# A change to a kernel

A Trainium2 kernel in Tile for eight cores. Each change is traced through the code before it is run; then its result is given, and at the end why.

## The inputs

From the reference program:

~~~python
D_MODEL = 1024
BATCH = 1
SEQ = 1024
DEPTH = 2
DIFF_HEADS = 4
DIFF_QK_DIM = 32
DIFF_V_DIM = 2 * DIFF_QK_DIM
ATTN_BLOCK = 128
DIL_HEADS = 6
DIL_HEAD_DIM = 64
DIL_PATTERNS = ((128, 1), (512, 4), (2048, 16))
DIL_BLOCK = 128
SSD_HEADS = 6
SSD_HEAD_DIM = 64
SSD_GROUPS = 2
SSD_HEADS_PER_GROUP = SSD_HEADS // SSD_GROUPS
SSD_STATE = 128
SSD_CONV = 4
SSD_CHUNK = 128
SSD_INNER = SSD_HEADS * SSD_HEAD_DIM
SSD_XBC = SSD_INNER + 2 * SSD_GROUPS * SSD_STATE
DIFF_WIDTH = DIFF_HEADS * DIFF_V_DIM
DIL_WIDTH = DIL_HEADS * DIL_HEAD_DIM
MIX_WIDTH = DIFF_WIDTH + DIL_WIDTH + SSD_INNER
IN_SIZES = (DIFF_HEADS * 2 * DIFF_QK_DIM, DIFF_HEADS * 2 * DIFF_QK_DIM, DIFF_WIDTH,
            DIL_WIDTH, DIL_WIDTH, DIL_WIDTH,
            SSD_INNER, SSD_XBC, SSD_HEADS)
IN_WIDTH = sum(IN_SIZES)
IN_OFFSETS = tuple(sum(IN_SIZES[:i + 1]) for i in range(len(IN_SIZES) - 1))
D_FF = 2816
FFN_CONV = 3
ROPE_THETA = 10000.0
NORM_EPS = 1e-6
~~~

The reference program's inputs, by name, type and shape, before any split over the cores:

~~~text
x: bfloat16 [1, 1024, 1024]
pre_mix_norm: bfloat16 [2, 1024]
w_in: bfloat16 [2, 1024, 3206]
diff_lambda: bfloat16 [2, 4, 32]
diff_head_norm: bfloat16 [2, 64]
ssd_conv_w: bfloat16 [2, 4, 896]
ssd_conv_b: bfloat16 [2, 896]
ssd_dt_bias: bfloat16 [2, 6]
ssd_A_log: bfloat16 [2, 6]
ssd_D: bfloat16 [2, 6]
ssd_norm: bfloat16 [2, 384]
w_out: bfloat16 [2, 1024, 1024]
post_mix_norm: bfloat16 [2, 1024]
pre_ffn_norm: bfloat16 [2, 1024]
ffn_up: bfloat16 [2, 1024, 5632]
ffn_conv_w: bfloat16 [2, 3, 5632]
ffn_conv_b: bfloat16 [2, 5632]
ffn_down: bfloat16 [2, 2816, 1024]
post_ffn_norm: bfloat16 [2, 1024]
~~~

## The kernel

This version passes the check below.

~~~python
import math
from contextlib import ExitStack
import numpy as np
import ml_dtypes
import concourse.bass as bass
from concourse import mybir
from concourse.libnrt import PhysicalAddress, get_dma_mask_from_physical, logical_to_physical_core_id
BF = mybir.dt.bfloat16
HF = mybir.dt.float16
F32 = mybir.dt.float32
A = mybir.AluOpType
F = mybir.ActivationFunctionType
X = mybir.AxisListType.X
PSUM = bass.MemoryType.PSUM
GROUPS = [list(range(8))]
D = 1024
S = 1024
DFF = 2816
FC = 352
FT = (128, 128, 96)
NEG = -1.0e30
EPS = 1e-6
bf16 = ml_dtypes.bfloat16
DBG = None
def input_shard_spec():
    return {"x": (None, ("core_a", "core_b", "hbm"), None)}
def _tables():
    r = np.arange(128)
    pos = np.arange(S, dtype=np.float64)
    tabs = np.zeros((2, 128, 2, S))
    qsc = np.zeros((2, 128, 1))
    perm = np.zeros((2, 128, 128))
    for t in range(2):
        half = 16 if t == 0 else 32
        inv = np.exp(-math.log(10000.0) * np.arange(half) / half)
        d = r % (2 * half)
        ang = pos[None, :] * inv[d % half][:, None]
        c, s = np.cos(ang), np.sin(ang)
        s = np.where((d < half)[:, None], -s, s)
        scale = (2 * half) ** -0.5
        valid = np.ones(128) if t else ((r < 32) | (r >= 96)).astype(np.float64)
        qsc[t, :, 0] = scale * valid
        tabs[t, :, 0] = c
        tabs[t, :, 1] = s
        perm[t, r ^ half, r] = 1.0
    def mult(dist, t):
        if t == 0:
            return (dist >= 0).astype(np.int64)
        c = ((dist <= 128).astype(np.int64) + ((dist % 4 == 0) & (dist <= 512)) + ((dist % 16 == 0) & (dist <= 2048)))
        return np.where(dist >= 0, c, 0)
    j = np.arange(S)
    maskq = np.zeros((2, 128, S))
    for t in range(2):
        cq = mult(7 * 128 + r[:, None] - j[None, :], t)
        maskq[t] = np.where(cq > 0, np.log(np.maximum(cq, 1)), NEG)
    eye = np.eye(128)
    sq = np.stack([(r[:, None] <= r[None, :]).astype(np.float64), eye], axis=1)
    fsq = np.stack([(r[:, None] <= r[None, :]), (r[:, None] > r[None, :]), np.ones((128, 128))], axis=1)
    sel = np.zeros((8, 80))
    for c in range(8):
        for a in range(8):
            for b in range(8):
                sel[c, a * 8 + b] = float(a < b < c)
            sel[c, 64 + a] = 0.0 if a < c else NEG
            sel[c, 72 + a] = float(a == c - 1)
    return dict(
        tabs=tabs.astype(np.float16), perm=perm.astype(np.float16), maskq=maskq.astype(np.float32), qsc=qsc.astype(np.float32),
        sq=sq.astype(bf16), eye=eye.astype(np.float16), fsq=fsq.astype(np.float32), sel=sel.astype(np.float32),
    )
def kernel(tc, ins, outs):
    nc = tc.nc
    T = {k: nc.inline_tensor(v, name=f"const_{k}") for k, v in _tables().items()}
    pid = nc.sync.partition_id()
    typ = nc.sync.snap(pid // 4)
    SYNC = mybir.DependencyInfo(mybir.DependencyClass.Sync, mybir.DependencyReason.DATA)
    NOSYNC = mybir.DependencyInfo(mybir.DependencyClass.NoSync, mybir.DependencyReason.DATA)
    def dbg(name, ap):
        if DBG is not None:
            DBG(tc, name, ap)
    def after(inst, *prev, info=SYNC):
        for p_ in prev:
            tc.add_manual_dep(inst.ins, p_.ins.name, info, reason="order")
    class Tables:
        cur = None
        load = None
        used = []
    def table(name):
        i = nc.scalar.preload_act_table_set(name)
        after(i, *Tables.used, info=NOSYNC)
        if Tables.load is not None:
            after(i, Tables.load, info=NOSYNC)
        Tables.load, Tables.used = i, []
    def act(out, in_, func, **kw):
        i = nc.scalar.activation(out, in_, func, **kw)
        if func in (F.Exp, F.Ln, F.Silu):
            after(i, Tables.load, info=NOSYNC)
            Tables.used.append(i)
        return i
    EXPSET, SILUSET = "natural_log_exp_and_others", "silu_and_others"
    with ExitStack() as es:
        cp = es.enter_context(tc.tile_pool(name="cp", bufs=1))
        wp = es.enter_context(tc.tile_pool(name="wp", bufs=1))
        hpool = es.enter_context(tc.tile_pool(name="hp", bufs=1))
        sp = es.enter_context(tc.tile_pool(name="sp", bufs=2))
        psum = {}
        nphase = [0]
        def phase(nb):
            if "st" in psum:
                psum["st"].close()
            st = psum["st"] = ExitStack()
            i_ = nphase[0]
            nphase[0] += 1
            psum["b"] = st.enter_context(tc.tile_pool(name=f"pb{i_}", bufs=nb, space=PSUM, reuse_waits="tile"))
            psum["s"] = st.enter_context(tc.tile_pool(name=f"ps{i_}", bufs=8 - 2 * nb, space=PSUM, reuse_waits="tile"))
        phase(2)
        def warm(n, width=128):
            pw = small([128, width])
            for _ in range(n):
                nc.tensor.matmul(pw[:], lhsT=ident, rhs=ident[:, 0:width], start=True, stop=True)
        def big(shape=(128, 1024), dt=F32):
            return psum["b"].tile(list(shape), dt, tag="big", name="big")
        def small(shape, dt=F32):
            return psum["s"].tile(list(shape), dt, tag="sm", name="sm")
        def lnexp(ss, n, cols, tag):
            ln = sp.tile([128, cols], F32, name=f"ln_{tag}")
            act(ln[:], ss, F.Ln, bias=eps[:], scale=1.0 / n)
            rs = sp.tile([128, cols], F32, name=f"rs_{tag}")
            act(rs[:], ln[:], F.Exp, scale=-0.5)
            return rs
        xin = cp.tile([128, D], BF, name="xin")
        nc.sync.dma_start(out=xin[:], in_=ins["x"][0])
        grow = cp.tile([128, 128], BF, name="grow")
        nc.vector.memset(grow[:], 0.0)
        table(EXPSET)
        eye = cp.tile([128, 128], HF, name="eye")
        nc.scalar.dma_start(out=eye[:], in_=T["eye"][:])
        ident = eye[:]
        sq = cp.tile([128, 2, 128], BF, name="sq")
        nc.scalar.dma_start(out=sq[:], in_=T["sq"][:])
        causT, identb = (sq[:, i, :] for i in range(2))
        crow = cp.tile([128, 128], BF, name="crow")
        nc.vector.memset(crow[:], 0.0)
        nc.sync.dma_start(out=grow[0:16, :], in_=ins["pre_mix_norm"][:, :].rearrange("l (a b) -> (l a) b", b=128))
        nc.sync.dma_start(out=grow[16:32, :], in_=ins["pre_ffn_norm"][:, :].rearrange("l (a b) -> (l a) b", b=128))
        nc.sync.dma_start(out=crow[0:56, :], in_=ins["ssd_conv_w"].rearrange("l c (a b) -> (l c a) b", b=128))
        eps = cp.tile([128, 1], F32, name="eps")
        nc.vector.memset(eps[:], EPS)
        one = cp.tile([128, 1], F32, name="one")
        nc.vector.memset(one[:], 1.0)
        gpt = small([128, 32], BF)
        nc.tensor.transpose(gpt[:], grow[0:32, :], identb[0:32, 0:32])
        gT = cp.tile([128, 32], F32, name="gT")
        nc.vector.tensor_copy(gT[:], gpt[:])
        W = [dict(), dict()]
        def load_qkv(l, which, *gate):
            if "qkv" not in W[l]:
                W[l]["qkv"] = wp.tile([128, 8, 3, 2, 64], BF, name="wqkv")
            w = W[l]["qkv"]
            src = ins["w_in"][l]
            for i, (d0, e0, e1) in enumerate(((0, 256, 64), (256, 384, 64), (512, 512, 64))):
                if i not in which:
                    continue
                offa = nc.sync.snap(pid * 64 + d0 + typ * (e0 + pid * e1))
                offb = nc.sync.snap(offa + typ * 64)
                for q, o in enumerate((offa, offb)):
                    after(nc.sync.dma_start(out=w[:, :, i, q, :], in_=src[:, bass.ds(o, 64)].rearrange("(k p) c -> p k c", p=128)), *gate)
        def load_ssd(l, *gate):
            w = wp.tile([128, 8, 1286], BF, name="wssd")
            for c0, c1 in ((384, 1286), (0, 384)):
                after(nc.sync.dma_start(out=w[:, :, c0:c1], in_=ins["w_in"][l][:, 1920 + c0:1920 + c1].rearrange("(k p) c -> p k c", p=128)), *gate)
            W[l]["ssd"] = w
        def load_out(l, *gate):
            w = wp.tile([128, 8, 1024], BF, name="wout")
            for h in range(2):
                after(nc.sync.dma_start(out=w[:, 4 * h:4 * h + 4, :], in_=ins["w_out"][l, 512 * h:512 * h + 512].rearrange("(k p) c -> p k c", p=128)), *gate)
            W[l]["out"] = w
        def load_up(l, *gate):
            w = wp.tile([128, 8, 2, FC], BF, name="wup")
            for gv in range(2):
                o = nc.sync.snap(pid * FC + gv * DFF)
                after(nc.sync.dma_start(out=w[:, :, gv, :], in_=ins["ffn_up"][l][:, bass.ds(o, FC)].rearrange("(k p) c -> p k c", p=128)), *gate)
            W[l]["up"] = w
        def load_down(l, fp, *gate):
            w = fp.tile([128, 8, 3, 1024], BF, name="wdown")
            for j in range(3):
                n = FT[j]
                after(nc.sync.dma_start(out=w[:n, :, j, :], in_=ins["ffn_down"][l].rearrange("(r c) d -> c r d", r=8)[j * 128:j * 128 + n]), *gate)
            W[l]["down"] = w
        load_qkv(0, (0, 1))
        x = cp.tile([128, D], F32, name="x")
        xb = cp.tile([128, D], BF, name="xin")
        def sumsq(src_halves, tag):
            ss = sp.tile([128, 2], F32, name=f"ss_{tag}")
            for h, s_ in enumerate(src_halves):
                jk = sp.tile([128, 512], BF, name="junk")
                nc.scalar.activation(jk[:], s_, F.Square, accum_out=ss[:, h:h + 1])
            tot = sp.tile([128, 1], F32, name=f"sst_{tag}")
            nc.vector.tensor_add(tot[:], ss[:, 0:1], ss[:, 1:2])
            return tot
        last_h = [None]
        def make_h(ss, goff, xsrc):
            rs = lnexp(ss[:], D, 1, "h")
            xn = sp.tile([128, D], HF, name="xnorm", bufs=1)
            hts = []
            tiles = [hpool.tile([128, 8, 2, 128], HF, name=f"HT{i}") for i in range(4)]
            with tc.collective(replica_groups=GROUPS, shared_outs=[t[:] for t in tiles], sems=4) as cc:
                incs = []
                for h in range(2):
                    c = slice(512 * h, 512 * h + 512)
                    nc.vector.tensor_scalar(xn[:, c], xsrc[:, c], rs[:], None, op0=A.mult)
                    pt = small([128, 4, 128], HF)
                    for k in range(4):
                        nc.tensor.transpose(pt[:, k, :], xn[:, (4 * h + k) * 128:(4 * h + k + 1) * 128], ident)
                    ht = hpool.tile([128, 4, 128], HF, name=f"hT{h}")
                    last_h[0] = nc.vector.tensor_mul(ht[:], pt[:], gT[:, goff + 4 * h:goff + 4 * h + 4].unsqueeze(2).broadcast_to([128, 4, 128]))
                    hts.append(ht)
                    for i in (2 * h, 2 * h + 1):
                        incs.append(cc.remote_dma_broadcast_einops(
                            tiles[i][:].rearrange("p r k t -> p r (k t)"),
                            ht[:, 2 * (i % 2):2 * (i % 2) + 2, :].rearrange("p k t -> p (k t)"),
                            remote_sem=cc.sems[i], repeat="R p f -> S p R f"))
                for i in range(4):
                    cc.wait_inc(cc.sems[i], incs[i], acquire=[tiles[i][:]])
                trig = cc.last_trigger
            return hts, tiles, trig
        def allgather(pool, src, n, name, dt=BF):
            t = pool.tile([128, 8, n], dt, name=name)
            with tc.collective(replica_groups=GROUPS, shared_outs=[t[:]], sems=1) as cc:
                inc = cc.remote_dma_broadcast_einops(t[:], src, remote_sem=cc.sems[0], repeat="R p f -> S p R f")
                cc.wait_inc(cc.sems[0], inc, acquire=[t[:]])
                trig = cc.last_trigger
            return t, trig
        def post_norm(pm, gain, last=False):
            ss = sp.tile([128, 2], F32, name="ss_a")
            mg = hpool.tile([128, D], F32, name="mg")
            tot = sp.tile([128, 1], F32, name="sst_a")
            for h in range(2):
                jk = sp.tile([128, 512], BF, name="junk")
                nc.scalar.activation(jk[:], pm[h][:], F.Square, accum_out=ss[:, h:h + 1])
            nc.vector.tensor_mul(mg[:, 0:512], pm[0][:], gain[:, 0:512])
            nc.vector.tensor_add(tot[:], ss[:, 0:1], ss[:, 1:2])
            nc.vector.tensor_mul(mg[:, 512:1024], pm[1][:], gain[:, 512:1024])
            rs = lnexp(tot[:], D, 1, "p")
            ss = sp.tile([128, 2], F32, name="ss_b")
            for h in range(2):
                c = slice(512 * h, 512 * h + 512)
                dst = xb if last else x
                nc.vector.scalar_tensor_tensor(dst[:, c], mg[:, c], rs[:], x[:, c], op0=A.mult, op1=A.add)
                if not last:
                    jk = sp.tile([128, 512], BF, name="junk")
                    nc.scalar.activation(jk[:], x[:, c], F.Square, accum_out=ss[:, h:h + 1])
            if last:
                return None
            tot = sp.tile([128, 1], F32, name="sst_b")
            nc.vector.tensor_add(tot[:], ss[:, 0:1], ss[:, 1:2])
            return tot
        ss = sumsq([xin[:, 0:512], xin[:, 512:1024]], "b")
        H0 = make_h(ss, 0, xin)
        nc.vector.tensor_copy(x[:], xin[:])
        h0 = last_h[0]
        gate0 = [h0]
        def load(dst, src, *gate):
            after(nc.sync.dma_start(out=dst, in_=src), *(gate or gate0))
        qsc = cp.tile([128, 1], F32, name="qsc")
        load(qsc[:], T["qsc"][bass.ds(typ, 1)].rearrange("o p b -> (o p) b"))
        perm = cp.tile([128, 128], HF, name="perm")
        load(perm[:], T["perm"][bass.ds(typ, 1)].rearrange("o p b -> (o p) b"))
        load_qkv(0, (2,), h0)
        tabs = cp.tile([128, 2, S], HF, name="tabs")
        load(tabs[:], T["tabs"][bass.ds(typ, 1)].rearrange("o p a b -> (o p) a b"))
        maskq = cp.tile([128, S], F32, name="maskq")
        load(maskq[:], T["maskq"][bass.ds(typ, 1)].rearrange("o p b -> (o p) b"))
        load_ssd(0, h0)
        brow = cp.tile([1, 2, 896], BF, name="brow")
        load(brow[:], ins["ssd_conv_b"][:, :].unsqueeze(0))
        sel = cp.tile([128, 80], F32, name="sel")
        load(sel[:], T["sel"][bass.ds(pid, 1)].rearrange("o b -> (o b)").partition_broadcast(128))
        fsq = cp.tile([128, 3, 128], F32, name="fsq")
        load(fsq[:], T["fsq"][:])
        ones65 = cp.tile([128, 128], HF, name="ones65")
        nc.vector.memset(ones65[:], 1.0)
        cpt = small([128, 56], BF)
        nc.tensor.transpose(cpt[:], crow[0:56, :], identb[0:56, 0:56])
        cT = cp.tile([128, 56], F32, name="cT")
        nc.vector.tensor_copy(cT[:], cpt[:])
        def bcast(name, ap, n, dt=BF):
            t = cp.tile([128, n], dt, name=name)
            load(t[:], ap.partition_broadcast(128))
            return t
        P = [dict(), dict()]
        def load_params(l):
            p = P[l]
            p["dtb"] = bcast(f"dtb{l}", ins["ssd_dt_bias"][l], 6)
            p["al"] = bcast(f"alog{l}", ins["ssd_A_log"][l], 6)
            p["D"] = bcast(f"ssdD{l}", ins["ssd_D"][l], 6)
            p["ssdn"] = bcast(f"ssdn{l}", ins["ssd_norm"][l], 384)
            p["dh"] = bcast(f"dhn{l}", ins["diff_head_norm"][l], 64)
            p["lm"] = bcast(f"lam{l}", ins["diff_lambda"][l].rearrange("a b -> (a b)"), 128)
        def load_norms(l):
            p = P[l]
            p["pmn"] = bcast(f"pmn{l}", ins["post_mix_norm"][l], D)
            p["pfn"] = bcast(f"pfn{l}", ins["post_ffn_norm"][l], D)
            fr = p["fr"] = cp.tile([4, 2, FC], BF, name=f"frow{l}")
            for gv in range(2):
                o = nc.sync.snap(pid * FC + gv * DFF)
                load(fr[0:3, gv, :], ins["ffn_conv_w"][l][:, bass.ds(o, FC)])
                load(fr[3:4, gv, :], ins["ffn_conv_b"][l:l + 1, bass.ds(o, FC)])
        def derive_mix(l):
            p = P[l]
            li = 0.8 - 0.6 * math.exp(-0.3 * l)
            lp = cp.tile([128, 2, 32], F32, name=f"lp{l}")
            lv = p["lm"][:].rearrange("p (a b c) -> p a b c", a=2, b=2)
            nc.vector.tensor_mul(lp[:], lv[:, :, 0, :], lv[:, :, 1, :])
            ls = cp.tile([128, 2], F32, name=f"ls{l}")
            nc.vector.reduce_sum(ls[:], lp[:], axis=X)
            p["dhn"] = cp.tile([128, 64], F32, name=f"dhg{l}")
            nc.vector.tensor_scalar_mul(p["dhn"][:], p["dh"][:], 1.0 - li)
            ea = cp.tile([128, 6], F32, name=f"ea{l}")
            le = cp.tile([128, 2], F32, name=f"le{l}")
            p["A"] = cp.tile([128, 6], F32, name=f"A{l}")
            p["nlam"] = cp.tile([128, 1], F32, name=f"nlam{l}")
            def exps():
                act(ea[:], p["al"][:], F.Exp)
                act(le[:], ls[:], F.Exp)
            def fin_A():
                nc.vector.tensor_scalar_mul(p["A"][:], ea[:], -1.0)
            def fin_lam():
                nc.vector.scalar_tensor_tensor(p["nlam"][:], le[:, 0:1], -1.0, le[:, 1:2], op0=A.mult, op1=A.add)
                nc.vector.tensor_scalar_add(p["nlam"][:], p["nlam"][:], -li)
            return exps, fin_A, fin_lam
        def derive_ffn(l):
            p = P[l]
            fr = p["fr"]
            pt = small([128, 6, 4], BF)
            t = cp.tile([128, 6, 4], F32, name=f"fT{l}")
            for gv in range(2):
                for j in range(3):
                    n = FT[j]
                    nc.tensor.transpose(pt[:n, 3 * gv + j, :], fr[:, gv, 128 * j:128 * j + n], identb[0:4, 0:4])
            nc.vector.tensor_copy(t[:, 0:6:3, :], pt[:, 0:6:3, :])
            nc.vector.tensor_copy(t[:, 1:6:3, :], pt[:, 1:6:3, :])
            nc.vector.tensor_copy(t[:96, 2:6:3, :], pt[:96, 2:6:3, :])
            p["fT"] = t
        diags = [None, None]
        def make_diags(l, *gate):
            dg = cp.tile([128, 4, 7, 128], HF, name="cdiag")
            for m in range(7):
                w4 = cT[:, 28 * l + m:28 * l + 28:7]
                i_ = nc.gpsimd.tensor_mul(dg[:, :, m, :], ident.unsqueeze(1).broadcast_to([128, 4, 128]), w4.unsqueeze(2).broadcast_to([128, 4, 128]))
                after(i_, *gate)
            diags[l] = dg
        make_diags(0)
        load_params(0)
        for l in range(2):
            p, w = P[l], W[l]
            if l == 0:
                hts, HT, trig_h = H0
            else:
                hts, HT, trig_h = make_h(ss, 8, x)
                warm(5)
            if l == 1:
                table(SILUSET)
            mxs = ExitStack()
            mp = mxs.enter_context(tc.tile_pool(name=f"mx{l}", bufs=1, reuse_waits="tile"))
            order = tc.manual_schedule(engines={mybir.EngineType.PE, mybir.EngineType.Activation, mybir.EngineType.DVE})
            order.__enter__()
            wq, wssd = w["qkv"], w["ssd"]
            raw = [mp.tile([128, S], HF, name=f"PT{i}", bufs=2)[:] for i in range(2)]
            qk = [mp.tile([128, S], HF, name=f"qk{i}") for i in range(2)]
            QT, KT = qk
            pqk = []
            mneg = mp.tile([128, 8, 2], F32, name="mneg")
            den = mp.tile([128, 8, 2], F32, name="den")
            osrc = mp.tile([128, 8, 128], HF, name="osrc")
            V = mp.tile([128, 8, 128], HF, name="V")
            def proj_qk(c, mid=None):
                pq = big((128, 2, 512))
                for k in range(8):
                    if k == 4 and mid is not None:
                        mid()
                    for i in range(2):
                        nc.tensor.matmul(pq[:, i, :], lhsT=wq[:, k, i].rearrange("p a b -> p (a b)"), rhs=HT[k // 2][:, 4 * c:4 * c + 4, k % 2, :], start=(k == 0), stop=(k == 7), skip_group_check=True)
                pqk.append(pq)
                cs = slice(512 * c, 512 * c + 512)
                nc.scalar.activation(raw[0][:, cs], pq[:, 0, :], F.Copy, scale=qsc[:])
                nc.scalar.activation(raw[1][:, cs], pq[:, 1, :], F.Copy)
            def rope(c):
                cs = slice(512 * c, 512 * c + 512)
                for i in range(2):
                    pw = small([128, 512])
                    nc.tensor.matmul(pw[:], lhsT=perm[:], rhs=raw[i][:, cs], start=True, stop=True)
                    t1 = mp.tile([128, 512], HF, name="ropet1", bufs=2)
                    nc.vector.tensor_mul(t1[:], raw[i][:, cs], tabs[:, 0, cs])
                    t2 = mp.tile([128, 512], HF, name="ropet2", bufs=2)
                    nc.vector.tensor_mul(t2[:], pw[:], tabs[:, 1, cs])
                    nc.vector.tensor_add(qk[i][:, cs], t1[:], t2[:])
            def proj_v(t0, t1, pv=None, c0=None):
                if pv is None:
                    pv, c0 = small([128, 4, 128]), t0
                for t in range(t0, t1):
                    for k in range(8):
                        nc.tensor.matmul(pv[:, t - c0, :], lhsT=HT[k // 2][:, t, k % 2, :], rhs=wq[:, k, 2].rearrange("p a b -> p (a b)"), start=(k == 0), stop=(k == 7))
                return pv, c0
            def evac_v(pv, c0):
                nc.scalar.activation(V[:, c0:c0 + 4, :], pv[:], F.Copy)
            Pq, PTs, Sc = {}, {}, {}
            def score_mm(qb):
                n = (qb + 1) * 128
                if n <= 512:
                    b = big((128, 2, 512))
                    pss = [b[:, 0, :], b[:, 1, :]]
                else:
                    pss = [big()[:, :], big()[:, :]]
                for k0 in range(0, n, 512):
                    kn = min(512, n - k0)
                    for a in range(2):
                        nc.tensor.matmul(pss[a][:, k0:k0 + kn], lhsT=QT[64 * a:64 * a + 64, qb * 128:qb * 128 + 128], rhs=KT[64 * a:64 * a + 64, k0:k0 + kn], start=True, stop=True)
                sc = mp.tile([128, 2, S if qb > 1 else 128 * (qb + 1)], F32, name="sc" if qb > 1 else f"sc{qb}", bufs=2 if qb > 1 else 1)
                Sc[qb] = (sc, pss)
            def score_max(qb, a):
                n = (qb + 1) * 128
                sc, pss = Sc[qb]
                nc.vector.tensor_tensor_reduce(out=sc[:, a, :n], in0=pss[a][:, :n], in1=maskq[:, (7 - qb) * 128:], scale=-1.0, scalar=-NEG, op0=A.add, op1=A.min, accum_out=mneg[:, qb, a:a + 1])
            def score(qb):
                score_mm(qb)
                score_max(qb, 0)
                score_max(qb, 1)
            def expo(qb, a=None):
                n = (qb + 1) * 128
                if a in (0, None):
                    Pq[qb] = mp.tile([128, 2, S], HF, name="pq", bufs=3)
                sc, pq = Sc[qb][0], Pq[qb]
                for a_ in ((0, 1) if a is None else (a,)):
                    act(pq[:, a_, :n], sc[:, a_, :n], F.Exp, scale=-1.0, bias=mneg[:, qb, a_:a_ + 1], accum_out=den[:, qb, a_:a_ + 1])
            def trans(qb):
                pq = Pq.pop(qb)
                nb = qb + 1
                PTs[qb] = []
                if qb < 4:
                    pt = small([128, 2, nb, 128], HF)
                    PT = mp.tile([128, 2, nb, 128], HF, name="PT1", bufs=2)
                    for a in range(2):
                        for kb in range(nb):
                            nc.tensor.transpose(pt[:, a, kb, :], pq[:, a, kb * 128:kb * 128 + 128], ident)
                        PTs[qb].append(PT[:, a])
                    nc.scalar.activation(PT[:], pt[:], F.Copy)
                    return
                for a in range(2):
                    pt = small([128, nb, 128], HF)
                    PT = mp.tile([128, nb, 128], HF, name=f"PT{a}", bufs=2)
                    for kb in range(nb):
                        nc.tensor.transpose(pt[:, kb, :], pq[:, a, kb * 128:kb * 128 + 128], ident)
                    if a == 0:
                        nc.scalar.activation(PT[:], pt[:], F.Copy)
                    else:
                        nc.vector.tensor_copy(PT[:], pt[:])
                    PTs[qb].append(PT[:])
            def av(qb):
                PT = PTs.pop(qb)
                rd = sp.tile([128, 2, 1], F32, name="rden")
                nc.vector.reciprocal(rd[:], den[:, qb, :].unsqueeze(2))
                po = small([128, 2, 64])
                for a in range(2):
                    for kb in range(qb + 1):
                        nc.tensor.matmul(po[:, a, :], lhsT=PT[a][:, kb, :], rhs=V[:, kb, 64 * a:64 * a + 64], start=(kb == 0), stop=(kb == qb))
                nc.vector.tensor_mul(osrc[:, qb, :].rearrange("p (a d) -> p a d", a=2), po[:], rd[:].broadcast_to([128, 2, 64]))
            def mt(shape, dt_, name):
                return mp.tile(list(shape), dt_, name=name)
            xs = mt([128, 7, 132], HF, "xs")
            siz = mt([128, 384], HF, "siz")
            dtx = mt([128, 6], F32, "dtx")
            cvs = mt([128, 7, 128], HF, "cvs")
            xn = mt([128, 5, 128], HF, "xn")
            xh = xn[:, 0:3, :].rearrange("p a (b c) -> p (a b) c", b=2)
            dt, a_, nab, edt, ldt, tot_ = (mt([128, 6], F32, n_) for n_ in ("dt", "a_", "nab", "edt", "ldt", "tot"))
            ag = mt([128, 6, 128], HF, "ag")
            eac = mt([128, 12], F32, "eac")
            st8 = mt([128, 396], BF, "st8")
            xdt = mt([128, 6, 64], HF, "xdt")
            yd = mt([128, 6, 64], F32, "yd")
            G = mt([128, 6, 128], BF, "G")
            R = {}
            def ssd_proj(mid=None):
                hs = mt([128, 7, 3], HF, "hs")
                for m0, m1 in ((0, 4), (4, 7)):
                    px = small([128, 4, 128])
                    for m in range(m0, m1):
                        for k in range(8):
                            nc.tensor.matmul(px[:, m - m0, :], lhsT=wssd[:, k, 384 + m * 128:384 + (m + 1) * 128], rhs=hts[k // 4][:, k % 4, :], start=(k == 0), stop=(k == 7))
                    nc.vector.tensor_copy(hs[:, m0:m1, :], px[:, 0:m1 - m0, 125:128])
                    nc.scalar.activation(xs[:, m0:m1, 3:131], px[:, 0:m1 - m0, :], F.Copy)
                    if m0 == 0 and mid is not None:
                        mid()
                R["halo"], R["trig"] = allgather(mp, hs[:].rearrange("p a b -> p (a b)"), 21, "halo", HF)
            def ssd_pz():
                pz = R["pz"] = small([128, 390])
                for k in range(8):
                    nc.tensor.matmul(pz[:, 0:384], lhsT=hts[k // 4][:, k % 4, :], rhs=wssd[:, k, 0:384], start=(k == 0), stop=(k == 7))
                for k in range(8):
                    nc.tensor.matmul(pz[:, 384:390], lhsT=hts[k // 4][:, k % 4, :], rhs=wssd[:, k, 1280:1286], start=(k == 0), stop=(k == 7))
                nc.vector.tensor_add(dtx[:], pz[:, 384:390], p["dtb"][:])
                nc.vector.scalar_tensor_tensor(nab[:], dtx[:], -1.0, dtx[:], op0=A.mult, op1=A.min)
            def ssd_siz():
                act(siz[:], R["pz"][:, 0:384], F.Silu)
            def ssd_halo():
                hpd = mt([128, 21, 8], F32, "hpd")
                nc.vector.tensor_mul(hpd[:], R["halo"][:].rearrange("p r f -> p f r"), sel[:, 72:80].unsqueeze(1).broadcast_to([128, 21, 8]))
                with nc.allow_low_precision("one nonzero term"):
                    nc.vector.reduce_sum(xs[:, :, 0:3], hpd[:].rearrange("p (a b) r -> p a b r", a=7), axis=X)
            def ssd_conv(mid=None):
                R["mix"] = derive_mix(l)
                pcv = [small([128, 4, 128]) for _ in range(2)]
                for m in range(7):
                    if m == 2 and mid is not None:
                        mid()
                    nc.tensor.matmul(pcv[m // 4][:, m % 4, :], lhsT=brow[:, l, 128 * m:128 * m + 128], rhs=ones65[0:1, :], start=True, stop=False)
                    for j in range(4):
                        nc.tensor.matmul(pcv[m // 4][:, m % 4, :], lhsT=diags[l][:, j, m, :], rhs=xs[:, m, j:j + 128], start=False, stop=(j == 3))
                if l == 0:
                    table(SILUSET)
                    ssd_siz()
                act(cvs[:, 0:4, :], pcv[0][:], F.Silu)
                act(cvs[:, 4:7, :], pcv[1][:, 0:3, :], F.Silu)
                table(EXPSET)
                act(edt[:], nab[:], F.Exp)
                act(ldt[:], edt[:], F.Ln, bias=one[:])
                R["mix"][0]()
            def ssd_D():
                nc.gpsimd.tensor_mul(yd[:], xh, p["D"][:].unsqueeze(2).broadcast_to([128, 6, 64]))
            esz = mt([128, 6, 64], F32, "esz")
            def ssd_esz():
                nc.gpsimd.tensor_mul(esz[:], siz[:].rearrange("p (a b) -> p a b", a=6), eac[:, 0:6].unsqueeze(2).broadcast_to([128, 6, 64]))
            def ssd_dt():
                R["mix"][1]()
                nc.vector.scalar_tensor_tensor(dt[:], dtx[:], 0.0, ldt[:], op0=A.max, op1=A.add)
                nc.vector.tensor_mul(a_[:], dt[:], p["A"][:])
                nc.gpsimd.tensor_mul(ag[:], fsq[:, 1:2, :].broadcast_to([128, 6, 128]), a_[:].unsqueeze(2).broadcast_to([128, 6, 128]))
            def ssd_ptn():
                ptn = small([128, 5, 128], HF)
                for m in range(5):
                    nc.tensor.transpose(ptn[:, m, :], cvs[:, m, :], ident)
                nc.vector.tensor_copy(xn[:], ptn[:])
            def ssd_pc():
                pc = small([128, 18])
                for i in range(3):
                    nc.tensor.matmul(pc[:, 6 * i:6 * i + 6], lhsT=fsq[:, i, :], rhs=a_[:], start=True, stop=True)
                act(eac[:], pc[:, 0:12], F.Exp)
                R["pc"] = pc
            def ssd_xd():
                pc = R["pc"]
                nc.vector.tensor_copy(tot_[:], pc[:, 12:18])
                nc.vector.tensor_copy(st8[:, 384:390], tot_[:])
                nc.vector.tensor_sub(st8[:, 390:396], tot_[:], st8[:, 384:390])
                nc.vector.tensor_mul(xdt[:], xh, dt[:].unsqueeze(2).broadcast_to([128, 6, 64]))
                xdd = R["xdd"] = mt([128, 6, 64], BF, "xdd")
                nc.vector.tensor_mul(xdd[:], xdt[:], eac[:, 6:12].unsqueeze(2).broadcast_to([128, 6, 64]))
            def ssd_state():
                xdd = R["xdd"]
                pst = small([128, 2, 192])
                for g in range(2):
                    nc.tensor.matmul(pst[:, g, :], lhsT=xn[:, 3 + g, :], rhs=xdd[:, 3 * g:3 * g + 3, :].rearrange("p a b -> p (a b)"), start=True, stop=True)
                nc.scalar.activation(st8[:, 0:384], pst[:].rearrange("p a b -> p (a b)"), F.Copy)
                R["sta"], R["trig"] = allgather(mp, st8[:], 396, "sta")
            def ssd_cb():
                pcb = small([128, 2, 128])
                for g in range(2):
                    nc.tensor.matmul(pcb[:, g, :], lhsT=cvs[:, 3 + g, :], rhs=cvs[:, 5 + g, :], start=True, stop=True)
                cbm = R["cbm"] = mt([128, 2, 128], BF, "cbm")
                nc.vector.tensor_mul(cbm[:], pcb[:], causT.unsqueeze(1).broadcast_to([128, 2, 128]))
            def ssd_decay():
                pl = big((128, 8, 128))
                for h in range(6):
                    nc.tensor.matmul(pl[:, h, :], lhsT=ag[:, h, :], rhs=causT, start=True, stop=True)
                E = R["E"] = mt([128, 6, 128], BF, "E")
                act(E[:], pl[:, 0:6, :], F.Exp)
            def ssd_yd():
                pyd = small([128, 6, 64])
                for h in range(6):
                    nc.tensor.matmul(pyd[:, h, :], lhsT=G[:, h, :], rhs=xdt[:, h, :], start=True, stop=True)
                nc.vector.tensor_add(yd[:], yd[:], pyd[:])
                ydf = yd[:].rearrange("p a b -> p (a b)")
                nc.gpsimd.tensor_mul(ydf, ydf, siz[:])
            def ssd_weights():
                sta = R["sta"]
                tt = mt([128, 8, 6], F32, "tt")
                nc.vector.tensor_add(tt[:], sta[:, :, 384:390], sta[:, :, 390:396])
                wt = mt([128, 8, 6, 8], F32, "y")
                nc.vector.tensor_mul(wt[:], tt[:].rearrange("p j h -> p h j").unsqueeze(1).broadcast_to([128, 8, 6, 8]), sel[:, 0:64].rearrange("p (c j) -> p c j", c=8).unsqueeze(2).broadcast_to([128, 8, 6, 8]))
                ws = mt([128, 8, 6], F32, "ws")
                nc.vector.reduce_sum(ws[:], wt[:], axis=X)
                nc.vector.tensor_add(ws[:], ws[:], sel[:, 64:72].unsqueeze(2).broadcast_to([128, 8, 6]))
                we = R["we"] = mt([128, 8, 6], F32, "we")
                act(we[:], ws[:], F.Exp)
            def ssd_we():
                sta, we = R["sta"], R["we"]
                pr = R["pr"] = sta[:, :, 0:384].rearrange("p c (a b) -> p c a b", a=6)
                for c in range(4):
                    nc.gpsimd.tensor_mul(pr[:, c], pr[:, c], we[:, c, :].unsqueeze(2).broadcast_to([128, 6, 64]))
            def ssd_prev():
                pr, we = R["pr"], R["we"]
                for c in (4, 5, 6, 7):
                    nc.vector.tensor_mul(pr[:, c], pr[:, c], we[:, c, :].unsqueeze(2).broadcast_to([128, 6, 64]))
            def ssd_G():
                E, cbm = R["E"], R["cbm"]
                for g in range(2):
                    nc.gpsimd.tensor_mul(G[:, 3 * g:3 * g + 3, :], E[:, 3 * g:3 * g + 3, :], cbm[:, g:g + 1, :].broadcast_to([128, 3, 128]))
            def ssd_out1():
                pr = R["pr"]
                ppv = small([128, 384])
                for n_, c in enumerate((0, 1, 2, 4, 5, 3, 6, 7)):
                    nc.tensor.matmul(ppv[:], lhsT=identb, rhs=pr[:, c].rearrange("p a b -> p (a b)"), start=(n_ == 0), stop=(n_ == 7))
                prev = R["prev"] = mt([128, 384], BF, "prev")
                nc.scalar.activation(prev[:], ppv[:], F.Copy)
            def ssd_out2():
                prev = R["prev"]
                pyo = R["pyo"] = small([128, 6, 64])
                for g in range(2):
                    nc.tensor.matmul(pyo[:, 3 * g:3 * g + 3, :].rearrange("p a b -> p (a b)"), lhsT=cvs[:, 5 + g, :], rhs=prev[:, 192 * g:192 * g + 192], start=True, stop=True)
            def ssd_y():
                pyo = R["pyo"]
                y = mt([128, 6, 64], F32, "y")
                nc.vector.tensor_mul(y[:], pyo[:], esz[:])
                nc.vector.tensor_add(y[:], y[:], yd[:])
                yf = R["yf"] = y[:].rearrange("p a b -> p (a b)")
                ssg = mt([128, 2], F32, "ssg")
                for g in range(2):
                    jk = sp.tile([128, 512], BF, name="junk")
                    nc.scalar.activation(jk[:, :192], yf[:, 192 * g:192 * g + 192], F.Square, accum_out=ssg[:, g:g + 1])
                R["rsg"] = lnexp(ssg[:], 192, 2, "g")
            osd = mt([128, 384], HF, "osd")
            def ssd_out3():
                yf, rsg = R["yf"], R["rsg"]
                for g in range(2):
                    gs = slice(192 * g, 192 * g + 192)
                    nc.vector.scalar_tensor_tensor(osd[:, gs], yf[:, gs], rsg[:, g:g + 1], p["ssdn"][:, gs], op0=A.mult, op1=A.mult)
                dbg(f"osd{l}", osd[:])
            od = mp.tile([128, 4, 64], F32, name="od")
            oq = mp.tile([128, 4, 64], F32, name="oq")
            sso = mp.tile([128, 4], F32, name="sso")
            odb = mp.tile([128, 4, 64], HF, name="odb")
            odf = odb[:].rearrange("p a b -> p (a b)")
            kidx = [5, 6, 7, 2, 3, 4, 0, 1]
            mT = [mp.tile([128, n_, 128], HF, name=f"mT{i_}") for i_, n_ in enumerate((3, 3, 2))]
            og = mp.tile([128, 8, 128], HF, name="og")
            srcs = []
            srcs.extend([osd[:, 0:128], osd[:, 128:256], osd[:, 256:384], og[:, 4, :], og[:, 5, :], og[:, 6, :], odf[:, 0:128], odf[:, 128:256]])
            pmx = []
            def tr(a0, a1, g):
                pt = small([128, 4, 128], HF)
                for i in range(a0, a1):
                    nc.tensor.transpose(pt[:, i - a0, :], srcs[i], ident)
                nc.vector.tensor_copy(mT[g][:], pt[:, 0:a1 - a0, :])
            def om(i, c):
                nc.tensor.matmul(pmx[c][:], lhsT=mT[i // 3][:, i % 3, :], rhs=w["out"][:, kidx[i], 512 * c:512 * c + 512], start=(i == omo[0]), stop=(i == omo[-1]), skip_group_check=True)
            def weights():
                gate0[0] = R["trig"]
                if l == 0:
                    load_norms(0)
                load_out(l, R["trig"])
                load_up(l, R["trig"])
                if l == 0:
                    load_params(1)
                    load_norms(1)
                    load_qkv(1, (0, 1, 2), R["trig"])
            def exchange():
                dbg(f"osrc{l}", osrc[:].rearrange("p a b -> p (a b)"))
                with tc.collective(replica_groups=GROUPS, shared_outs=[og[:]], sems=1) as cc:
                    inc = cc.remote_dma_broadcast_einops(og[:], osrc[:], remote_sem=cc.sems[0], rearrange="R P S F -> S P R F")
                    cc.wait_inc(cc.sems[0], inc, acquire=[og[:]])
                pmx.extend([small([128, 512]) for _ in range(2)])
            def combine1():
                nc.vector.scalar_tensor_tensor(od[:], og[:, 0:4, 64:128], p["nlam"][:], og[:, 0:4, 0:64], op0=A.mult, op1=A.add)
                nc.vector.tensor_mul(oq[:], od[:], od[:])
                nc.vector.reduce_sum(sso[:], oq[:], axis=X)
                R["rso"] = lnexp(sso[:], 64, 4, "o")
            def combine2():
                for h in range(4):
                    nc.vector.scalar_tensor_tensor(odb[:, h, :], od[:, h, :], R["rso"][:, h:h + 1], p["dhn"][:], op0=A.mult, op1=A.mult)
                dbg(f"od{l}", odb[:].rearrange("p a b -> p (a b)"))
            omo = (0, 1, 2, 3, 4, 5, 6, 7)
            if l == 0:
                proj_qk(0)
                proj_qk(1, lambda: rope(0))
                evac_v(*proj_v(0, 4))
                rope(1)
                v1 = proj_v(4, 8)
                score(7)
                evac_v(*v1)
                expo(7)
                def first():
                    score_mm(6)
                    score_max(6, 0)
                ssd_proj(first)
                weights()
                score_max(6, 1)
                trans(7)
                ssd_pz()
                expo(6)
                score(5)
                ssd_halo()
                ssd_conv()
                av(7)
                ssd_dt()
                ssd_ptn()
                score_mm(4)
                ssd_pc()
                ssd_xd()
                ssd_D()
                ssd_state()
                ssd_esz()
                load_ssd(1, R["trig"])
                expo(5)
                score_max(4, 0)
                score_max(4, 1)
                trans(6)
                R["mix"][2]()
                trans(5)
                av(6)
                expo(4)
                ssd_cb()
                ssd_decay()
                score(3)
                av(5)
                trans(4)
                expo(3)
                ssd_weights()
                ssd_we()
                ssd_G()
                score(2)
                score(1)
                score(0)
                av(4)
                trans(3)
                expo(2)
            else:
                ssd_proj()
                ssd_pz()
                ssd_siz()
                proj_qk(0)
                ssd_halo()
                proj_qk(1, lambda: rope(0))
                ssd_conv(lambda: rope(1))
                score(7)
                evac_v(*proj_v(0, 4))
                ssd_dt()
                ssd_ptn()
                expo(7, 0)
                score_mm(6)
                score_max(6, 0)
                ssd_pc()
                ssd_xd()
                expo(7, 1)
                score_max(6, 1)
                evac_v(*proj_v(4, 8))
                ssd_D()
                ssd_state()
                ssd_esz()
                weights()
                R["mix"][2]()
                trans(7)
                expo(6)
                score(5)
                ssd_cb()
                ssd_decay()
                trans(6)
                av(7)
                ssd_weights()
                ssd_we()
                expo(5)
                score(4)
                ssd_G()
                trans(5)
                expo(4)
                score(3)
                av(6)
                trans(4)
                expo(3)
                score(2)
                score(1)
                score(0)
                av(5)
                trans(3)
                expo(2)
                av(4)
            expo(1)
            expo(0)
            ssd_prev()
            trans(2)
            ssd_yd()
            av(3)
            ssd_out1()
            trans(1)
            trans(0)
            av(2)
            ssd_out2()
            av(1)
            av(0)
            exchange()
            ssd_y()
            ssd_out3()
            warm(10)
            tr(0, 3, 0)
            warm(8)
            for i in range(3):
                om(i, 0)
                om(i, 1)
            combine1()
            tr(3, 6, 1)
            for i in range(3, 6):
                om(i, 0)
                om(i, 1)
            combine2()
            tr(6, 8, 2)
            for c in range(2):
                om(6, c)
                om(7, c)
            warm(70)
            mxs.close()
            ss = post_norm(pmx, p["pmn"])
            order.__exit__(None, None, None)
            dbg(f"x{l}", x[:])
            phase(3)
            hts, HT, trig_f = make_h(ss, 16 + 8 * l, x)
            derive_ffn(l)
            warm(24)
            table(SILUSET)
            if l == 0:
                make_diags(1, trig_f)
            ffs = ExitStack()
            fp = ffs.enter_context(tc.tile_pool(name=f"ff{l}", bufs=1, reuse_waits="tile"))
            load_down(l, fp, trig_f)
            wup, wd, fT = w["up"], w["down"], p["fT"]
            aTs = [fp.tile([128, 8, 128], BF, name=f"aT{j}") for j in range(3)]
            pu = {}
            order = [(0, 0), (1, 0), (0, 1), (1, 1), (0, 2), (1, 2)]
            with tc.collective(replica_groups=GROUPS, shared_outs=[t[:] for t in aTs], sems=3) as cc:
                def conv(gv, j):
                    n = FT[j]
                    u = pu.pop((gv, j))
                    f_ = fT[:n, 3 * gv + j, :]
                    acc = fp.tile([128, S], F32, name="acc", bufs=3)
                    nc.scalar.activation(acc[:n, :], u[:n, :], F.Identity, scale=f_[:, 2:3], bias=f_[:, 3:4])
                    nc.vector.scalar_tensor_tensor(acc[:n, 1:], u[:n, :S - 1], f_[:, 1:2], acc[:n, 1:], op0=A.mult, op1=A.add)
                    nc.vector.scalar_tensor_tensor(acc[:n, 2:], u[:n, :S - 2], f_[:, 0:1], acc[:n, 2:], op0=A.mult, op1=A.add)
                    return acc
                def mmul(gv, j, k):
                    n = FT[j]
                    for c in range(2):
                        nc.tensor.matmul(pu[(gv, j)][:n, 512 * c:512 * c + 512], lhsT=wup[:, k, gv, 128 * j:128 * j + n], rhs=HT[k // 2][:, 4 * c:4 * c + 4, k % 2, :], start=(k == 0), stop=(k == 7), skip_group_check=True)
                for gj in order[:2]:
                    pu[gj] = big()
                for k in range(8):
                    for gj in order[:2]:
                        mmul(*gj, k)
                sgs = {}
                incs = []
                for i, (gv, j) in enumerate(order):
                    if i >= 2:
                        pu[(gv, j)] = big()
                        for k in range(8):
                            mmul(gv, j, k)
                    n = FT[j]
                    acc = conv(gv, j)
                    if gv == 0:
                        sg = fp.tile([128, S], BF, name="sg", bufs=2)
                        act(sg[:n, :], acc[:n, :], F.Silu)
                        sgs[j] = sg
                    else:
                        at = fp.tile([128, 8, 128], BF, name=f"at{j}")
                        nc.vector.tensor_mul(at[:n].rearrange("p a b -> p (a b)"), sgs[j][:n, :], acc[:n, :])
                        incs.append(cc.remote_dma_broadcast_einops(aTs[j][:n], at[:n], remote_sem=cc.sems[j], rearrange="R P S F -> S P R F"))
                table(EXPSET)
                for j in range(3):
                    cc.wait_inc(cc.sems[j], incs[j], acquire=[aTs[j][:]])
                trig_a = cc.last_trigger
            pd = [small([128, 512]) for _ in range(2)]
            for j in range(3):
                n = FT[j]
                for r, c in ([(r, c) for r in range(8) for c in range(2)] if j < 2 else [(r, c) for c in range(2) for r in range(8)]):
                        nc.tensor.matmul(pd[c][:], lhsT=aTs[j][:n, r, :], rhs=wd[:n, r, j, 512 * c:512 * c + 512], start=(j == 0 and r == 0), stop=(j == 2 and r == 7), skip_group_check=True)
            if l == 0:
                warm(70)
            ffs.close()
            ss = post_norm(pd, p["pfn"], last=(l == 1))
            if l == 0:
                phase(2)
            dbg(f"xf{l}", x[:])
        psum["st"].close()
        outg = [hpool.tile([128, 8, 256], BF, name=f"HT{i}") for i in range(4)]
        for t in outg:
            nc.gpsimd.memset(t[:], 0.0)
        same = all(logical_to_physical_core_id(c, 0, trn_type="TRN2") == logical_to_physical_core_id(c, 1, trn_type="TRN2") for c in range(128))
        with tc.collective(replica_groups=GROUPS, shared_outs=[t[:] for t in outg], sems=4) as cc:
            for arm in tc.SwitchCoreId([mybir.EngineType.Pool], n=128 if same else 512):
                rank = arm.logical % 8
                to = logical_to_physical_core_id(arm.logical - rank, arm.node_id_4, trn_type="TRN2")
                mask = get_dma_mask_from_physical(arm.pa.phys, to)
                pa = PhysicalAddress.from_phys(to)
                for i in range(4):
                    cc.remote_dma(outg[i][:, rank, :], xb[:, 256 * i:256 * i + 256], remote_sem=cc.sems[i], pid=pa.pnc, routing_id=pa.rid, dma_engine_mask=mask)
                if rank == 0:
                    for i in range(4):
                        total = 0
                        for r in range(8):
                            fr = logical_to_physical_core_id(arm.logical + r, arm.node_id_4, trn_type="TRN2")
                            total += bin(get_dma_mask_from_physical(fr, to)).count("1")
                        cc.wait_inc(cc.sems[i], total, acquire=[outg[i][:]])
        for i in range(4):
            nc.sync.dma_start(out=outs[0][0][:, 256 * i:256 * i + 256].rearrange("(r p) f -> p r f", p=128), in_=outg[i][:])
~~~

## The check

Each version is built for the chip and then run in the instruction-level simulator with its race detector on. The run must end, and the outputs must be finite and agree with the reference within bounds. A version can fail by a data race, a semaphore race, a deadlock, NaN or inf, wrong values, a read of memory that it has not written, or a refusal by the build. The simulator fills memory that was never written with NaN and refuses most reads of bytes that still belong to an earlier tile. Tile gives a tile its slot at its first write; tiles of one tag take their slots in the order in which the code first writes them, while other ready work may be reordered; a deadlock over slots is found when the kernel is built.

## Change 1, to the kernel above

~~~diff
--- before.py
+++ after.py
@@ -406,7 +406,10 @@
             Pq, PTs, Sc = {}, {}, {}
             def score_mm(qb):
                 n = (qb + 1) * 128
-                if n <= 512:
+                if n <= 256:
+                    b = small((128, 2, 256))
+                    pss = [b[:, 0, :], b[:, 1, :]]
+                elif n <= 512:
                     b = big((128, 2, 512))
                     pss = [b[:, 0, :], b[:, 1, :]]
                 else:
@@ -677,7 +680,7 @@
                 for h in range(4):
                     nc.vector.scalar_tensor_tensor(odb[:, h, :], od[:, h, :], R["rso"][:, h:h + 1], p["dhn"][:], op0=A.mult, op1=A.mult)
                 dbg(f"od{l}", odb[:].rearrange("p a b -> p (a b)"))
-            omo = (0, 1, 2, 3, 4, 5, 6, 7)
+            omo = (3, 4, 5, 6, 7, 0, 1, 2)
             if l == 0:
                 proj_qk(0)
                 proj_qk(1, lambda: rope(0))
@@ -727,11 +730,11 @@
                 ssd_we()
                 ssd_G()
                 score(2)
+                trans(3)
                 score(1)
                 score(0)
+                expo(2)
                 av(4)
-                trans(3)
-                expo(2)
             else:
                 ssd_proj()
                 ssd_pz()
@@ -776,10 +779,10 @@
                 trans(4)
                 expo(3)
                 score(2)
+                av(5)
+                trans(3)
                 score(1)
                 score(0)
-                av(5)
-                trans(3)
                 expo(2)
                 av(4)
             expo(1)
@@ -788,32 +791,31 @@
             trans(2)
             ssd_yd()
             av(3)
-            ssd_out1()
             trans(1)
             trans(0)
             av(2)
-            ssd_out2()
             av(1)
             av(0)
             exchange()
-            ssd_y()
-            ssd_out3()
+            ssd_out1()
+            ssd_out2()
             warm(10)
-            tr(0, 3, 0)
-            warm(8)
-            for i in range(3):
-                om(i, 0)
-                om(i, 1)
-            combine1()
             tr(3, 6, 1)
             for i in range(3, 6):
                 om(i, 0)
                 om(i, 1)
+            combine1()
+            ssd_y()
             combine2()
+            ssd_out3()
             tr(6, 8, 2)
+            for i in range(6, 8):
+                om(i, 0)
+                om(i, 1)
+            tr(0, 3, 0)
             for c in range(2):
-                om(6, c)
-                om(7, c)
+                for i in range(3):
+                    om(i, c)
             warm(70)
             mxs.close()
             ss = post_norm(pmx, p["pmn"])
~~~

### Trace

1. Hunks in order.
 - `score_mm`: for n ≤ 256 (qb 0 and 1) the scores go to `small((128, 2, 256))`, tag "sm", instead of `big((128, 2, 512))`.
 - `omo` becomes (3, 4, 5, 6, 7, 0, 1, 2), which moves the start and stop flags of the `pmx` groups.
 - l == 0 tail: `trans(3)` moves before `score(1)`, and `expo(2)` before `av(4)`.
 - l == 1 tail: `av(5)` and `trans(3)` move before `score(1)`.
 - Common tail: `ssd_out1` and `ssd_out2` move after `exchange()`. `ssd_y` and `ssd_out3` move among the combines, `warm(8)` goes, and the `tr`/`om` order becomes 1, 2, 0.

2. Shapes of the new score tile. 2 × 256 × 4 bytes = 2048 bytes per partition, exactly one PSUM bank. For qb=1, n=256 and the k0 loop makes one trip with kn=256, so a=0 writes bytes 0..1023 and a=1 writes bytes 1024..2047. For qb=0, n=128: bytes 0..511 and 1024..1535. `score_max` reads `pss[a][:, :n]`, which stays inside. The mask slice for qb=1 starts at 768 and has 256 columns, so the shapes agree. Every byte read is written first.

3. Does the second start flag harm the first half? Each a is a single matmul with `start=True, stop=True`. By the Trainium skill's PSUM page, the second start clears written-bits over the bank, not data. Nothing accumulates onto half 0 afterwards, so the values stand.

4. Which part of the array do the two matmuls use? The line is `lhsT=QT[64 * a:64 * a + 64, ...], rhs=KT[64 * a:64 * a + 64, ...]`. For a=0 the contraction is on partitions 0..63, row groups 0 and 1. For a=1 it is on partitions 64..127, row groups 2 and 3. They are disjoint row tiles, back to back on PE, with nothing between them.
 Both outputs cover 128 partitions of the same bank. The Trainium skill's PSUM page states that different row tiles may not access one PSUM bank at the same time and that software must synchronise them; such writes raise a collision, or give silently wrong sums at tiny widths. Disjoint columns do not help, since the conflict is by bank and quadrant. The page on TensorE says that matmuls in distinct row groups run concurrently, starting about 4 ns apart. A 256-column stream takes over 100 ns, so the two overlap.

5. Does anything order them? Both are on the PE queue, so a dependency inside one tile yields queue order only. `manual_schedule` fixes PE order, again only issue order. No `after(...)` is placed in `score_mm`, and no other engine stands between the a=0 and a=1 matmuls. In-order start and completion does not keep the two streams from writing in the same cycles. The conflict is therefore open.

6. Did the earlier form have this overlap? `big((128, 2, 512))` gives each a 512 fp32, one whole bank, so a=0 and a=1 wrote different banks. For n > 512 each a has its own two-bank tile. The diff removes that separation for qb 1 and 0, in both layers: four pairs in all.
 Other one-bank mixtures in the code differ. In `ssd_conv`, `brow` sits on partition 0 and `diags` on partitions 0..127, so the row groups overlap; likewise 128 and 96 rows in the down projection.

7. Slots of "sm" in the mixer: `phase(2)` gives 8 - 4 = 4. In l == 0, `trans(3)` takes one, freed by its ACT copy; that copy follows `expo(3)`, already queued. `score(1)` and `score(0)` take one each, freed by two DVE reduces into `sc1` and `sc0`. `av(4)` takes one, freed by a DVE multiply. No reader sits behind a PE instruction that waits on the slot.
 In l == 1, `av(5)` needs PT tiles from `trans(5)`, earlier in the list, and `trans(3)` needs `expo(3)`, also earlier. Both close.

8. `trans(0)` with "PT1" at two buffers: `trans(3)`, `trans(2)`, `trans(1)`, `trans(0)`. The fourth takes the slot of `trans(2)`, freed by `av(2)`, which PE issues after the transposes of `trans(0)`. Only the ACT copy waits, and `av(2)` depends on an earlier copy. Live at that point are pt(1) at most, pt(0) and po(2), three of four slots. No cycle.

9. Tail slots, in first-write order: ppv, pyo, pw, pt(3..6), pmx[0], pmx[1], pt(6..8), pt(0..3), and pw again for `warm(70)`. ppv is freed by the `prev` copy and each pw after its last matmul. pyo stays until `ssd_y`. When pmx[1] is first written, pyo and pmx[0] are live, and pt is freed by the DVE copy to `mT[1]`. pt(6..8) then takes a slot beside pmx[0] and pmx[1], since `ssd_y`, pyo's last reader, precedes `combine2` on DVE.
 DVE order is mT[1] copy, `combine1`, `ssd_y`, `combine2`, `ssd_out3`, mT[2] copy. None of these before the last waits for a later PE instruction, since pyo's matmuls precede `warm(10)`. No deadlock.

10. Names and data in the tail. `R["pyo"]` is set in `ssd_out2` before `ssd_y`; `R["yf"]` and `R["rsg"]` are set in `ssd_y` before `ssd_out3`; `R["rso"]` comes from `combine1` before `combine2`. `osd` is written before `tr(0, 3, 0)` and `odb` before `tr(6, 8, 2)`. The tag "y" is held first by `wt`, last read by its reduce in `ssd_weights`, long before `y`.

11. `pmx` flags. For each c the order is 3, 4, 5, 6, 7, then 0, 1, 2. Start falls on i=3 and stop on i=2, the first and last issued. `kidx[i]` and `mT[i // 3][:, i % 3]` go with i, so the sum has the same terms. pmx[0] and pmx[1] are separate tiles, hence separate banks.

12. Weighing. The reordered tail and its flags close. What stays open is the pair of row tiles writing one bank in `score_mm` for qb=1 and 0, met first at `score(1)` in layer 0. It needs no unlucky schedule, because the two matmuls are neighbours on PE. The data need not come out wrong in the simulator, so a race report on the PSUM bank is the likelier first sign than wrong values. The forecast is a data race by PSUM bank conflict; the residual doubt is whether the detector covers two writes from the same engine.

Verdict before the run: it fails with a data race (chance of passing: 10 in 100).

### Result

The version failed with a data race.

~~~text
concourse.bass_interp.WorkerRaceCondition: Worker process crashed during simulation: 1 (exit code 1), 2 (exit code 1), 3 (exit code 1), 4 (exit code 1), 5 (exit code 1), 6 (exit code 1), 7 (exit code 1), 8 (exit code 1)
Worker 1 raised bass_rust.PsumBankConflict: PSUM bank conflict (core 0): PE WRITE(sm_866) and the earlier PE WRITE(sm_866) both use PSUM bank 4, partitions 0-31, and nothing orders them: the earlier instruction is PE instruction #713 and engine PE is only synchronized with PE instructions through #681. PSUM collision: two Tensor Engine matmuls from different row tiles (stationary operands at SBUF partitions 0 and 64, tiling mode 64x128) write the same PSUM bank quadrant (partitions 0-127 and 0-127) without ordering. The PE array runs different row tiles of one tiling mode concurrently; on trn2 [cut]
Prior Instruction I-867 :  PE Matmult wait:S[DVE_88]>=65 out=[dt.float32@sm_866_set:[[512, 128], [1, 256]]] in=[dt.float16@qk1_240_set:[[1024, 64], [1, 256]], dt.float16@qk0_239_set+128:[[1024, 64], [1, 128]]] start_tensor_calc=True stop_tensor_calc=True tile_size=(64, 128) tile_position=(0, 0) ldweights=False  layer=timed_kernel
Current Instruction I-868 :  PE Matmult out=[dt.float32@sm_866_set+256:[[512, 128], [1, 256]]] in=[dt.float16@qk1_240_set+65536:[[1024, 64], [1, 256]], dt.float16@qk0_239_set+65664:[[1024, 64], [1, 128]]] start_tensor_calc=True stop_tensor_calc=True tile_size=(64, 128) tile_position=(64, 0) ldweights=False  update:S[PE_88]+=2 layer=timed_kernel
Prior Instruction Traceback:
File "kernel.py", line 734, in kernel
score(1)
File "kernel.py", line 428, in score
score_mm(qb)
File "kernel.py", line 420, in score_mm
nc.tensor.matmul(pss[a][:, k0:k0 + kn], lhsT=QT[64 * a:64 * a + 64, qb * 128:qb * 128 + 128], rhs=KT[64 * a:64 * a + 64, k0:k0 + k
~~~

## Trying a fix

Step 4 found it: I-867 and I-868, tile positions (0, 0) and (64, 0), write sm_866 in PSUM bank 4; PE is synchronized only through #681, before #713. Each value of `a` needs its own bank, which two `small` tiles supply while keeping the change's release of `big`.

~~~diff
--- before.py
+++ after.py
@@ -408,6 +408,5 @@
                 n = (qb + 1) * 128
                 if n <= 256:
-                    b = small((128, 2, 256))
-                    pss = [b[:, 0, :], b[:, 1, :]]
+                    pss = [small((128, 256))[:, :] for _ in range(2)]
                 elif n <= 512:
                     b = big((128, 2, 512))
~~~

PSUM tiles are padded to a bank and live tiles never share one, so the two row tiles part for qb 1 and 0 in both layers. The pair now takes two of four "sm" slots. Its DVE reduces wait for no later PE work, and earlier `trans` and `av` tiles are freed by ACT or DVE work already ahead, so no slot cycle appears. The reordered tail has not yet run and carries most of the remaining risk. Chance of passing: 88 in 100.

The patched version passed the check.

The run confirms that with one `small` tile per `a` the check passes, the reordered tail and the `omo` flags included; the patched version was not run on a chip. The patch cures the fault: each row tile writes its own bank, so the two matmuls need no ordering between them. It gives up the one-bank packing, so each such score takes two of the four "sm" slots, while `big` stays free as the change wanted.

## Why change 1 failed

The rule is on the Trainium skill's PSUM page: two TensorE matmuls from different row tiles of one tiling mode may not write one PSUM bank and quadrant unordered. The passing kernel protected these lines with `big((128, 2, 512))`, 512 fp32 and so a whole bank per `a`.

A chip would be harmed too: the page measured error 1004 for such writes at 4 or more fp32 columns, and here there are 256 or 128.

The trace in hindsight. The forecast was right, with the right cause. Step 4 decided it by reading the row tiles off `QT[64 * a:64 * a + 64` and setting them against one bank; step 5 closed off any ordering, and step 6 named the two-bank layout that was lost. Step 12's doubt, "whether the detector covers two writes from the same engine", is settled: it does. The reordered tail and the `omo` flags, closed in steps 7 to 11, stand unchanged in the patched version, which passed.

To carry over. When a change moves outputs of matmuls from different row tiles of one tiling mode (here stationary operands starting at partitions 0 and 64) into one PSUM bank, check that they write different quadrants of it or that a wait on the first one's completion or an explicit drain stands between them; otherwise give each row tile its own bank. PE queue order and disjoint columns do not separate them.
